# A change to a kernel

A Trainium2 kernel in raw Bass. Each change is traced through the code before it is run; then its result is given, and at the end why.

## The inputs

From the reference program:

~~~python
D_MODEL = 1024
BATCH = 1
SEQ = 128
DEPTH = 2
DEC_BATCH = 1
DEC_SEQ = 256
PAST_LEN = 128
GRID_W = 64
D_FOURIER = 256
N_FOURIER_GROUPS = 4
FOURIER_GROUP_DIM = D_FOURIER // N_FOURIER_GROUPS
NA_HEADS = 8
NA_HEAD_DIM = 64
D_NA = NA_HEADS * NA_HEAD_DIM
NA_MAX_ROWS = 8
NA_COLS = 16
NA_COL_BLOCK = 16
NA_BAND = 32
POOL_WINDOWS = (2, 4, 8, 16)
N_POOL_GROUPS = 4
D_POOL = 256
POOL_GROUP_DIM = D_POOL // N_POOL_GROUPS
D_IN = D_FOURIER + 3 * D_NA + D_POOL
IN_SPLITS = (D_FOURIER, D_FOURIER + D_NA, D_FOURIER + 2 * D_NA, D_FOURIER + 3 * D_NA)
N_BRANCHES = 3
PEER_HEADS = 8
PEER_N_KEYS = 128
PEER_N_EXPERTS = PEER_N_KEYS * PEER_N_KEYS
PEER_D_KEY = 256
PEER_TOPK = 16
TOKEN_BLOCK = 128
DENSE_BLOCK_THRESHOLD = 2048
EPS = 1e-6
NEG_INF = -1e30
kernel_name = "hybrid_dit_fnet_natten_pool_peer_step"
_drawn_inputs = setup_inputs
def setup_inputs(seed: int = 0) -> dict:
    key = jax.random.key(seed)
    ks = jax.random.split(key, 32)
    def nrm(k, shape, scale):
        return jax.random.normal(k, shape, jnp.float32) * scale
    return {
        "x_prompt": nrm(ks[0], (BATCH, SEQ, D_MODEL), 1.0),
        "x_sample": nrm(ks[1], (DEC_BATCH, DEC_SEQ, D_MODEL), 1.0),
        "cache_k": nrm(ks[2], (DEC_BATCH, DEPTH, NA_HEADS, PAST_LEN, NA_HEAD_DIM), 1.0),
        "cache_v": nrm(ks[3], (DEC_BATCH, DEPTH, NA_HEADS, PAST_LEN, NA_HEAD_DIM), 1.0),
        "c": nrm(ks[4], (DEC_BATCH, D_MODEL), 1.0),
        "c_ctx": nrm(ks[5], (D_MODEL,), 1.0),
        "w_ada": nrm(ks[6], (DEPTH, D_MODEL, 6 * D_MODEL), D_MODEL ** -0.5),
        "b_ada": nrm(ks[7], (DEPTH, 6 * D_MODEL), 0.02),
        "g_attn": 1.0 + nrm(ks[8], (DEPTH, D_MODEL), 0.02),
        "g_ffn": 1.0 + nrm(ks[9], (DEPTH, D_MODEL), 0.02),
        "w_in": nrm(ks[10], (DEPTH, D_MODEL, D_IN), D_MODEL ** -0.5),
        "w_fourier": nrm(ks[11], (DEPTH, D_FOURIER, D_MODEL), D_FOURIER ** -0.5),
        "w_pool_grp": nrm(ks[12], (DEPTH, N_POOL_GROUPS, POOL_GROUP_DIM, POOL_GROUP_DIM), POOL_GROUP_DIM ** -0.5),
        "pool_scale": 1.0 + nrm(ks[13], (DEPTH, D_POOL), 0.02),
        "w_pool": nrm(ks[14], (DEPTH, D_POOL, D_MODEL), D_POOL ** -0.5),
        "rel_bias": nrm(ks[15], (DEPTH, NA_HEADS, 2 * NA_MAX_ROWS - 1, 2 * NA_COLS - 1), 0.1),
        "w_attn": nrm(ks[16], (DEPTH, D_NA, D_MODEL), D_NA ** -0.5),
        "w_gate": nrm(ks[17], (DEPTH, D_MODEL, N_BRANCHES * D_MODEL), D_MODEL ** -0.5),
        "b_gate": nrm(ks[18], (DEPTH, N_BRANCHES * D_MODEL), 0.02),
        "w_out": nrm(ks[19], (DEPTH, D_MODEL, D_MODEL), D_MODEL ** -0.5),
        "peer_wq": nrm(ks[20], (DEPTH, D_MODEL, PEER_HEADS * PEER_D_KEY), D_MODEL ** -0.5),
        "peer_keys": nrm(ks[21], (DEPTH, PEER_HEADS, 2, PEER_N_KEYS, PEER_D_KEY // 2), (PEER_D_KEY // 2) ** -0.5),
        "peer_u": nrm(ks[22], (DEPTH, PEER_N_EXPERTS, D_MODEL), D_MODEL ** -0.5),
        "peer_v": nrm(ks[23], (DEPTH, PEER_N_EXPERTS, D_MODEL), PEER_HEADS ** -0.5),
        "g_final": 1.0 + nrm(ks[24], (D_MODEL,), 0.02),
    }
def setup_inputs(seed=0):
    import zlib
    import numpy as np
    out = dict(_drawn_inputs(seed))
    spreads = {}
    factors = {'pool_scale': 3.218, 'rel_bias': 4.103, 'b_gate': 4.513, 'g_final': 7.979, 'g_ffn': 3.432}
    for name, (base, spread) in spreads.items():
        noise = np.random.default_rng([zlib.crc32(name.encode()), seed]).standard_normal(out[name].shape)
        drawn = base * np.exp(spread * noise) if base else spread * noise
        out[name] = __import__('jax').numpy.asarray(drawn.astype(out[name].dtype))
    for name, factor in factors.items():
        out[name] = (out[name] * factor).astype(out[name].dtype)
    return out
~~~

## The kernel

This version passes the check below. Parts that the changes do not touch are left out, as marked.

~~~python
from contextlib import ExitStack
import concourse.bass as bass
from concourse import mybir
from concourse.alu_op_type import AluOpType as ALU
F32 = mybir.dt.float32
F32R = mybir.dt.float32r
U32 = mybir.dt.uint32
ACT = mybir.ActivationFunctionType
AX = mybir.AxisListType.X
P = 128
D = 1024
DEPTH = 2
TB = 3
T = TB * P
KC = D // P
HEADS = 8
DH = 64
GRID = 64
RB = 15 * 31
KEYS = 128
TOPK = 16
EPS = 1e-6
UW = 1024
HB = 512
SLOTS = 4
U_ADA = 0
U_IN = U_ADA + 6 * KC
U_GF = U_IN + 2 * KC
U_WF = U_GF + KC
U_GP = U_WF + 2
U_WP = U_GP + KC
U_GA = U_WP + 2
U_WA = U_GA + KC
U_OUT = U_WA + 4
U_Q = U_OUT + KC
U_PEER = U_Q + 2 * KC
UNITS = U_PEER + 2 * KEYS
PAIRS = UNITS // 2
assert UNITS % SLOTS == 0
C_ADA = 0
C_IN = C_ADA + 12
C_GF = C_IN + 12
C_WF = C_GF + 6
C_GP = C_WF + 6
C_WP = C_GP + 6
C_GA = C_WP + 6
C_WA = C_GA + 6
C_OUT = C_WA + 6
C_Q = C_OUT + 6
C_V = C_Q + 12
ACCS = C_V + 6
assert ACCS % 6 == 0
STEPS = HEADS * TB
X_MOD = 0
X_HT = X_MOD + 8
X_ZT = X_HT + KC
X_FC = X_ZT + 10
X_FP = X_FC + TB
X_PD = X_FP + 2
X_PY = X_PD + 2
X_ATT = X_PY + 2
X_MT = X_ATT + 3 * STEPS
X_H2 = X_MT + KC
X_QT = X_H2 + KC
X_SC = X_QT + 16
X_IT = X_SC + 12
X_G = X_IT + TB
X_U = X_G + T // 4
AUXS = X_U + KEYS
assert AUXS % 2 == 0
GT = 16
GN = 8
GGROUPS = KEYS // GN
BODY = 2 * GN
def att_order():
    order = []
    for i in range(STEPS + 2):
        order.append([(kind, j) for kind, j in (("s", i), ("t", i - 1), ("v", i - 2)) if 0 <= j < STEPS])
    return order
ATT = att_order()
ATT_USE = {}
# ... lines 82 to 84 left out
def build(nc, a, o):
    with ExitStack() as ctx:
        def sb(name, shape, dt=F32):
            return ctx.enter_context(nc.sbuf_tensor(name, shape, dt))
        def sem(name):
            return ctx.enter_context(nc.semaphore(name))
        X = sb("x", [P, TB, D])
        Z = sb("z", [P, TB, 2 * D])
        Zf = Z[:].rearrange("p t n -> p (t n)")
        XN = Zf[:, 0:TB * D].rearrange("p (t n) -> p t n", t=TB)
        HRAW = Zf[:, TB * D:2 * TB * D].rearrange("p (k t) -> p k t", k=KC)
        M = Z[:, :, 0:D]
        GCH = Zf.rearrange("p (s t n) -> p s t n", s=2, n=GN)
        LTh = sb("lt_hi", [P, KC, T], F32R)
        LTl = sb("lt_lo", [P, KC, T], F32R)
        BTh = sb("bt_hi", [P, 8, T], F32R)
        BTl = sb("bt_lo", [P, 8, T], F32R)
        raw = sb("raw", [P, SLOTS, UW])
        whi = sb("whi", [P, SLOTS, UW], F32R)
        wlo = sb("wlo", [P, SLOTS, UW], F32R)
        U = sb("u", [P, 13568])
        def part(at, n, **k):
            v = U[:, at:at + n]
            return v.rearrange(*k["r"][:1], **k["r"][1]) if "r" in k else v
        BADA = part(0, 6 * D)
        MODR = part(6 * D, 6 * D)
        GTB = part(0, TB * D, r=("p (t n) -> p t n", dict(t=TB)))
        ZFT = part(0, 2 * T, r=("p (c t) -> p c t", dict(c=2)))
        ZCS = part(768, TB * 512, r=("p (t c n) -> p t c n", dict(t=TB, c=2)))
        DT = part(2304, 2 * T, r=("p (c t) -> p c t", dict(c=2)))
        XTMP = part(0, 512)
        QT = part(3072, 4 * T, r=("p (c t) -> p c t", dict(c=4)))
        KT = part(4608, 4 * T, r=("p (c t) -> p c t", dict(c=4)))
        BIAS = part(6144, 4096, r=("p (b h n) -> p b h n", dict(b=2, h=HEADS)))
        S = part(10240, 768, r=("p (s n) -> p s n", dict(s=2)))
        PR = part(11008, 768, r=("p (s n) -> p s n", dict(s=2)))
        PT = part(11776, 768, r=("p (s k q) -> p s k q", dict(s=2, k=3)))
        KCT = part(12544, 512, r=("p (c n) -> p c n", dict(c=4)))
        VC = part(13056, 512)
        KEYT = part(0, 16 * KEYS, r=("p (h n) -> p h n", dict(h=16)))
        PQT = part(2048, 16 * T, r=("p (h t) -> p h t", dict(h=16)))
        CAND = part(2048, 2048, r=("p (h a b) -> p h a b", dict(h=HEADS, a=TOPK)))
        OH = part(4096, 2048, r=("p (h k a) -> p h k a", dict(h=HEADS, k=TOPK)))
        STG = part(4096, 4096, r=("p (s g t n) -> p s g t n", dict(s=2, g=GGROUPS, t=GT)))
        GATE2 = part(2048, 2048, r=("p (c n) -> p c n", dict(c=2)))
        SV = part(8192, 256, r=("p (h k) -> p h k", dict(h=16)))
        SI = part(8448, 256, r=("p (h k) -> p h k", dict(h=16))).bitcast(U32)
        SIF = part(8704, 256, r=("p (h q k) -> p h q k", dict(h=HEADS, q=2)))
        TOP = part(8960, 128, r=("p (h k) -> p h k", dict(h=HEADS)))
        POS = part(9088, 128, r=("p (h k) -> p h k", dict(h=HEADS))).bitcast(U32)
        PA = part(9216, 128, r=("p (h k) -> p h k", dict(h=HEADS))).bitcast(U32)
        PB = part(9344, 128, r=("p (h k) -> p h k", dict(h=HEADS))).bitcast(U32)
        PAB = part(9472, 256, r=("p (q h k) -> p q h k", dict(q=2, h=HEADS)))
        SEL = part(9728, 384, r=("p (q h k) -> p q h k", dict(q=3, h=HEADS)))
        SELf = part(9728, 384, r=("p (q m) -> p q m", dict(q=3)))
        SELT = part(10112, 3 * T, r=("p (q t) -> p q t", dict(q=3)))
        HOT = part(11264, 1024, r=("p (s q n) -> p s q n", dict(s=4, q=2)))
        ACTB = part(12288, 768, r=("p (s t) -> p s t", dict(s=2)))
        GFIN = part(0, D)
        ident = sb("ident", [P, P])
        iota = sb("iota", [P, P])
# ... lines 146 to 152 left out
        cond = sb("cond", [P, 2, KC])
# ... lines 154 to 162 left out
        acc = [ctx.enter_context(nc.psum_tensor(f"acc{i}", [P, HB], F32)) for i in range(6)]
        aux = [ctx.enter_context(nc.psum_tensor(f"aux{i}", [P, HB], F32)) for i in range(2)]
        gate_rows = nc.dram_tensor("gate_rows", (2, 2, D), F32, kind="Internal").ap()
        gmat = nc.dram_tensor("gmat", (GGROUPS, P, T * GN), F32, kind="Internal").ap()
        bias_rows = nc.dram_tensor("bias_rows", (DEPTH * HEADS, GRID, RB), F32, kind="Internal").ap()
        toeplitz = nc.dram_tensor("toeplitz", (DEPTH, GRID, HEADS, 7 * GRID), F32, kind="Internal").ap()
        pair_landed = [sem("pair_landed0"), sem("pair_landed1")]
        hi_ready = sem("hi_ready")
        lo_ready = sem("lo_ready")
        unit_used = sem("unit_used")
        acc_done = sem("acc_done")
        acc_free = sem("acc_free")
        aux_done = sem("aux_done")
        aux_free = sem("aux_free")
# ... lines 177 to 180 left out
        toeplitz_stored = sem("toeplitz_stored")
        silu_ready = sem("silu_ready")
        layer_free = sem("layer_free")
        bada_landed = sem("bada_landed")
        cols_landed = sem("cols_landed")
        cond_ready = sem("cond_ready")
        modr_ready = sem("modr_ready")
# ... lines 188 to 219 left out
        hot_ready = sem("hot_ready")
# ... lines 221 to 223 left out
        group_landed = [sem("group_landed0"), sem("group_landed1")]
        act_ready = sem("act_ready")
        w_ready = sem("w_ready")
# ... lines 227 to 229 left out
        NSTG = T // GT
        block = ctx.enter_context(nc.Block())
        def accum(use):
            return acc[use % 6]
        @block.sync
        def _(sp):
            for t, src in ((ident, "ident"), (iota, "iota"), (mask, "mask"), (dft_c, "dft_c"), (dft_p, "dft_p"),
                           (dft_s, "dft_s"), (pool_p, "pool_p"), (pool_s, "pool_s"), (cond, "cond")):
                sp.dma_start(t[:], a[src]).then_inc(const_landed, 16)
            sp.dma_start(X[:, 0, :], a["x_prompt"]).then_inc(x_landed, 16)
            sp.dma_start(X[:, 1:3, :], a["x_sample"].rearrange("(b p) n -> p b n", p=P)).then_inc(x_landed, 16)
            with sp.Fori(0, DEPTH) as l:
                def pairs(u0, u1, source):
                    for i, u in enumerate(range(u0, u1, 2)):
                        q = u // 2
                        sp.wait_ge(lo_ready, l * UNITS + u + 2)
                        sp.dma_start(raw[:, u % SLOTS:u % SLOTS + 2, :], source(i)).then_inc(pair_landed[q % 2], 16)
                def rows(w, n0):
                    v = w[bass.ds(l, 1)].rearrange("o (k s p) n -> p (o k) s n", p=P, s=2)
                    return lambda i: v[:, i, :, n0:n0 + UW]
                sp.wait_ge(layer_free, l + 1)
                sp.dma_start(BADA, a["b_ada"][bass.ds(l, 1)].to_broadcast([P, 6 * D])).then_inc(bada_landed, 16)
                sp.dma_start(gcol[:], a["gcol"][bass.ds(l, 1)].rearrange("o p s k -> (o p) s k")).then_inc(cols_landed, 16)
                sp.dma_start(pscale[:], a["pool_scale"][bass.ds(l, 1)].rearrange("o p s -> (o p) s")).then_inc(cols_landed, 16)
                for g in range(4):
                    sp.dma_start(wpg[64 * (g % 2):64 * (g % 2) + 64, g // 2, 64 * (g % 2):64 * (g % 2) + 64],
                                 a["w_pool_grp"][bass.ds(l, 1), g].rearrange("o c e -> (o c) e")).then_inc(cols_landed, 16)
                for p in range(6):
                    pairs(U_ADA + p * KC, U_ADA + (p + 1) * KC, rows(a["w_ada"], p * D))
                    if p == 3:
                        sp.wait_ge(modr_ready, l * 6 + 3)
                        for s in range(2):
                            sp.dma_start(gate_rows[0, s:s + 1, :], MODR[64 * s:64 * s + 1, 2 * D:3 * D]).then_inc(rows_stored, 16)
                pairs(U_IN, U_IN + 4, rows(a["w_in"], 0))
                sp.wait_ge(modr_ready, l * 6 + 6)
                for s in range(2):
                    sp.dma_start(gate_rows[1, s:s + 1, :], MODR[64 * s:64 * s + 1, 5 * D:6 * D]).then_inc(rows_stored, 16)
# ... lines 267 to 269 left out
                for b in range(2):
                    for r2 in range(2):
                        r = 2 * b + r2
                        sp.dma_start(BIAS[64 * r2:64 * r2 + 64, b],
                                     toeplitz[bass.ds(l, 1), :, :, (3 - r) * GRID:(7 - r) * GRID]
                                     .rearrange("o q h n -> (o q) h n")).then_inc(att_landed, 16)
                sp.dma_start(KCT, a["cache_k"][bass.ds(l, 1)].rearrange("o p c n -> (o p) c n")).then_inc(att_landed, 16)
                sp.dma_start(VC.rearrange("p (h d) -> p h d", h=HEADS),
                             a["cache_v"][bass.ds(l, 1)].rearrange("o h k d -> (o k) h d")).then_inc(att_landed, 16)
                v = a["w_in"][bass.ds(l, 1)].rearrange("o (k s p) n -> p (o k) s n", p=P, s=2)
                pairs(U_IN + 4, U_IN + 8, lambda i: v[:, i + 2, :, 0:UW])
# ... lines 281 to 286 left out
                sp.wait_ge(four_done, l + 1)
                sp.dma_start(GTB, a["b_gate"][bass.ds(l, 1), 0:1, :].to_broadcast([P, TB, D])).then_inc(bgate_landed, 16)
                wg = a["w_gate"][bass.ds(l, 1)].rearrange("o (k s p) n -> p (o k) s n", p=P, s=2)
                pairs(U_GF + 4, U_WF, lambda i: wg[:, i + 2, :, 0:UW])
# ... lines 291 to 297 left out
                sp.wait_ge(gtb_free, l * 3 + 2)
                sp.dma_start(GTB, a["b_gate"][bass.ds(l, 1), 1:2, :].to_broadcast([P, TB, D])).then_inc(bgate_landed, 16)
                pairs(U_GA + 4, U_WA, lambda i: wg[:, i + 2, :, UW:2 * UW])
                pairs(U_WA, U_OUT, rows(a["w_attn"], 0))
                sp.wait_ge(att_done, l + 1)
                for s in range(2):
                    sp.dma_start(Z[:, s, D:2 * D], gate_rows[0, s:s + 1, :].to_broadcast([P, D])).then_inc(gate1_landed, 16)
                pairs(U_OUT, U_Q, rows(a["w_out"], 0))
                pairs(U_Q, U_Q + 4, rows(a["peer_wq"], 0))
                sp.wait_ge(out_done, l + 1)
                sp.dma_start(KEYT, a["keys"][bass.ds(l, 1)].rearrange("o p h n -> (o p) h n")).then_inc(keys_landed, 16)
                wq = a["peer_wq"][bass.ds(l, 1)].rearrange("o (k s p) n -> p (o k) s n", p=P, s=2)
                pairs(U_Q + 4, U_Q + 8, lambda i: wq[:, i + 2, :, 0:UW])
# ... lines 311 to 318 left out
                    sp.wait_ge(stage_stored[s], l * (8 * NSTG) + 8 * NSTG)
                for s in range(2):
                    sp.dma_start(GATE2[:, s, :], gate_rows[1, s:s + 1, :].to_broadcast([P, D])).then_inc(gate2_landed, 16)
                with sp.Fori(0, KEYS // BODY) as i:
                    for k in range(BODY // 2):
                        n = 2 * k
                        if n % GN == 0:
                            s = n // GN
                            sp.wait_ge(w_ready, l * KEYS + i * BODY + n - (GN if s else 0) + 1)
                            sp.dma_start(GCH[:, s].rearrange("p t n -> p (t n)"),
                                         gmat[bass.ds(i * 2 + s, 1)].rearrange("o p n -> (o p) n")).then_inc(group_landed[s], 16)
                        q = U_PEER + 4 * k
                        sp.wait_ge(lo_ready, l * UNITS + i * (2 * BODY) + q + 2)
                        sp.dma_start(raw[:, 0:2, :], a["ut"][bass.ds(l * KEYS + i * BODY + n, 2)].rearrange("s p n -> p s n")).then_inc(pair_landed[0], 16)
                        sp.wait_ge(lo_ready, l * UNITS + i * (2 * BODY) + q + 4)
                        sp.dma_start(raw[:, 2:4, :], a["peer_v"][bass.ds(l * P, P), bass.ds(i * BODY + n, 2), :]).then_inc(pair_landed[1], 16)
            sp.wait_ge(layer_free, DEPTH + 1)
            sp.dma_start(GFIN, a["g_final"].to_broadcast([P, D])).then_inc(gfin_landed, 16)
            sp.wait_ge(y_ready, 1)
            sp.dma_start(o["y_prompt"], X[:, 0, :]).then_inc(y_stored, 16)
# ... lines 339 to 342 left out
        def _(pool):
            pool.sem_inc(lo_ready, SLOTS)
            pool.wait_ge(start_ready, 1)
            def root(n):
                pool.wait_ge(ms_ready, n)
                pool.tensor_tensor(rstd[:], ms[:], nhalf[:], ALU.pow).then_inc(rstd_ready, 1)
            def lo(value, slot):
                pool.wait_ge(hi_ready, value)
                pool.tensor_tensor(wlo[:, slot], raw[:, slot], whi[:, slot].bitcast(F32), ALU.subtract).then_inc(lo_ready, 1)
            with pool.Fori(0, DEPTH) as l:
                root(l * 2 + 1)
                with pool.Fori(0, (U_Q + 4) // 4) as i:
                    for s in range(SLOTS):
                        lo(l * UNITS + i * 4 + s + 1, s)
                root(l * 2 + 2)
                with pool.Fori(0, (UNITS - U_Q - 4) // 4) as i:
                    for s in range(SLOTS):
                        lo(l * UNITS + i * 4 + U_Q + 4 + s + 1, s)
            root(2 * DEPTH + 1)
        @block.scalar
        def _(act):
# ... lines 364 to 367 left out
            for n in range(DEPTH):
                for h in range(HEADS):
                    src = bass.AP(tensor=bias_rows.tensor, offset=(n * HEADS + h) * GRID * RB + 4 * 31 + 15,
                                  ap=[[RB - 1, GRID], [31, 7], [1, GRID]])
                    act.dma_start(toeplitz[n, :, h, :].rearrange("q (r k) -> q r k", r=7), src).then_inc(toeplitz_stored, 16)
            act.wait_ge(const_landed, 16 * 9)
            act.activation(cond[:], cond[:], ACT.Silu).then_inc(silu_ready, 1)
            with act.Fori(0, DEPTH) as l:
                def hi(u):
                    q = u // 2
                    act.wait_ge(pair_landed[q % 2], l * (8 * PAIRS) + 16 * (q // 2 + 1))
                    act.wait_ge(unit_used, l * UNITS + u + 1)
                    act.activation(whi[:, u % SLOTS], raw[:, u % SLOTS], ACT.Copy).then_inc(hi_ready, 1)
                for u in range(0, U_GF):
                    hi(u)
                def exps(i):
                    n = P if i % TB == 0 else T
                    act.wait_ge(s_ready, l * STEPS + i + 1)
                    if i >= 2:
                        act.wait_ge(pt_ready, l * STEPS + i - 1)
                    act.activation(PR[:, i % 2, 0:n], S[:, i % 2, 0:n], ACT.Exp, bias=nmax[:, i % 2:i % 2 + 1],
                                   accum_out=rsum[:, i % 2:i % 2 + 1]).then_inc(p_ready, 1)
                def sigmoid(g):
                    for t in range(TB):
                        act.wait_ge(gate_sum, l * 9 + 3 * g + t + 1)
                        act.activation(GTB[:, t], GTB[:, t], ACT.Sigmoid).then_inc(gate_ready, 1)
# ... lines 394 to 403 left out
                for t in range(TB):
                    act.wait_ge(top_ready, l * TB + t + 1)
                    act.activation(SEL[:, 2], SEL[:, 2], ACT.Exp).then_inc(exp_ready, 1)
                def stages(g, first):
                    for s in range(2):
                        if not first:
                            act.wait_ge(stage_stored[s], l * (8 * NSTG) + g * 16)
                        for j in range(4):
                            use = X_G + 4 * s + j
                            act.wait_ge(aux_done, l * AUXS + g * 8 + use + 1)
                            act.activation(STG[:, s, :, 4 * j:4 * j + 4, :].rearrange("p g t n -> p t g n"),
                                           aux[use % 2][:].rearrange("p (t g n) -> p t g n", t=4, n=GN), ACT.Copy)\
                               .then_inc(aux_free, 1)
                        act.drain().then_inc(stage_ready, 1)
                stages(0, True)
                with act.Fori(1, NSTG // 2) as g:
                    stages(g, False)
                with act.Fori(0, KEYS // 2) as k:
                    for j in range(4):
                        act.wait_ge(pair_landed[j // 2], l * (8 * PAIRS) + k * 16 + (4 * U_PEER + 16))
                        act.wait_ge(unit_used, l * UNITS + k * 4 + U_PEER + j + 1)
                        act.activation(whi[:, j], raw[:, j], ACT.Copy).then_inc(hi_ready, 1)
                    for j in range(2):
                        use = X_U + j
                        act.wait_ge(aux_done, l * AUXS + k * 2 + use + 1)
                        act.wait_ge(w_ready, l * KEYS + k * 2 + j + 1)
                        act.activation(ACTB[:, j], aux[use % 2][:, 0:T], ACT.Gelu_apprx_tanh).then_inc(act_ready, 1)
                        act.wait_ge(act_ready, l * KEYS + k * 2 + j + 1)
                        act.sem_inc(aux_free, 1)
        @block.tensor
        def _(pe):
            pe.sem_inc(unit_used, SLOTS)
            pe.wait_ge(const_landed, 16 * 9)
            with pe.Fori(0, DEPTH) as l:
                def unit(u, lt, chunk, use, first, last):
                    pe.wait_ge(lo_ready, l * UNITS + u + 1 + SLOTS)
                    s = u % SLOTS
                    for t in range(TB):
# ... lines 442 to 448 left out
                                               start=first and n == 0, stop=last and n == 2)
                                if last and n == 2:
                                    mm.then_inc(acc_done, 1)
                    pe.drain().then_inc(unit_used, 1)
                def bank(use):
                    pe.wait_ge(aux_free, l * AUXS + use + 1)
                    return aux[use % 2]
                pe.wait_ge(cond_ready, l + 1)
                for p in range(6):
                    for k in range(KC):
                        u = U_ADA + p * KC + k
                        pe.wait_ge(lo_ready, l * UNITS + u + 1 + SLOTS)
                        for h in range(2):
                            use = C_ADA + 2 * p + h
                            if k == 0:
                                pe.wait_ge(acc_free, l * ACCS + use + 1)
                            for n, (x, w) in enumerate(((LTh, whi), (LTh, wlo), (LTl, whi))):
                                mm = pe.matmul(accum(use)[:], x[:, k, 0:P], w[:, u % SLOTS, h * HB:(h + 1) * HB],
                                               start=(k == 0 and n == 0), stop=(k == KC - 1 and n == 2))
                            if k == KC - 1:
                                mm.then_inc(acc_done, 1)
                        pe.drain().then_inc(unit_used, 1)
                pe.wait_ge(modr_ready, l * 6 + 6)
                for n, p in enumerate((0, 1, 3, 4)):
                    for q in range(2):
                        b = bank(X_MOD + 2 * n + q)
                        for j in range(4):
                            at = p * D + (4 * q + j) * P
                            mm = pe.transpose(b[:, j * P:(j + 1) * P], MODR[:, at:at + P], ident[:])
                        mm.then_inc(aux_done, 1)
                def turn(src, base):
                    for k in range(KC):
                        b = bank(base + k)
                        for t in range(TB):
                            mm = pe.transpose(b[:, t * P:(t + 1) * P], src[:, t, k * P:(k + 1) * P], ident[:])
                        mm.then_inc(aux_done, 1)
                pe.wait_ge(xn_ready, l * 2 + 1)
                turn(XN, X_HT)
# ... lines 487 to 574 left out
                for k in range(16):
                    b = bank(X_QT + k)
                    for t in range(TB):
                        mm = pe.transpose(b[:, t * P:(t + 1) * P], Z[:, t, k * P:(k + 1) * P], ident[:])
                    mm.then_inc(aux_done, 1)
                pe.wait_ge(pqt_ready, l + 1)
                pe.wait_ge(keys_landed, l * 16 + 16)
                for t in range(TB):
                    for q in range(4):
                        b = bank(X_SC + 4 * t + q)
                        for j in range(4):
                            mm = pe.matmul(b[:, j * P:(j + 1) * P], PQT[:, 4 * q + j, t * P:(t + 1) * P], KEYT[:, 4 * q + j, :],
                                           start=True, stop=True)
                        mm.then_inc(aux_done, 1)
                for t in range(TB):
                    pe.wait_ge(sel_ready, l * TB + t + 1)
                    b = bank(X_IT + t)
                    for q in range(3):
                        mm = pe.transpose(b[:, q * P:(q + 1) * P], SELf[:, q, :], ident[:])
                    mm.then_inc(aux_done, 1)
                with pe.Fori(0, T // GT) as g:
                    for j in range(GT):
                        use = X_G + j // 4
                        if j % 4 == 0:
                            pe.wait_ge(aux_free, l * AUXS + g * (GT // 4) + use + 1)
                        pe.wait_ge(hot_ready, l * T + g * GT + j + 1)
                        mm = pe.matmul(aux[use % 2][:, (j % 4) * P:(j % 4 + 1) * P], HOT[:, j % 4, 0, :], HOT[:, j % 4, 1, :],
                                       start=True, stop=True)
                        if j % 4 == 3:
                            mm.then_inc(aux_done, 1)
                for b in range(6):
                    pe.wait_ge(acc_free, l * ACCS + C_V + b + 1)
                def experts(k, first, last):
                    for j in range(2):
                        pe.wait_ge(lo_ready, l * UNITS + k * 4 + U_PEER + j + 1 + SLOTS)
                        pe.wait_ge(aux_free, l * AUXS + k * 2 + X_U + j + 1)
                        b = aux[(X_U + j) % 2]
                        for c in range(KC):
                            for n, (w, x) in enumerate(((whi, LTh), (whi, LTl), (wlo, LTh))):
                                mm = pe.matmul(b[:, 0:T], w[:, j, c * P:(c + 1) * P], x[:, c, :],
                                               start=(c == 0 and n == 0), stop=(c == KC - 1 and n == 2))
                        mm.then_inc(aux_done, 1)
                        pe.drain().then_inc(unit_used, 1)
                    for j in range(2):
                        pe.wait_ge(lo_ready, l * UNITS + k * 4 + U_PEER + 2 + j + 1 + SLOTS)
                        pe.wait_ge(w_ready, l * KEYS + k * 2 + j + 1 + 2)
                        for t in range(TB):
                            wh, wl = (x[:, j, t * P:(t + 1) * P] for x in (BTh, BTl))
                            for n, (x, w) in enumerate(((wh, whi), (wh, wlo), (wl, whi))):
                                for h in range(2):
                                    mm = pe.matmul(accum(C_V + 2 * t + h)[:], x, w[:, 2 + j, h * HB:(h + 1) * HB],
                                                   start=(first and j == 0 and n == 0), stop=(last and j == 1 and n == 2),
                                                   skip_group_check=True)
                                    if last and j == 1 and n == 2:
                                        mm.then_inc(acc_done, 1)
                        pe.drain().then_inc(unit_used, 1)
                experts(0, True, False)
                with pe.Fori(1, KEYS // 2 - 1) as k:
                    experts(k, False, False)
                experts(KEYS // 2 - 1, False, True)
        @block.vector
        def _(dve):
# ... lines 637 to 639 left out
            dve.sem_inc(acc_free, 6)
            dve.sem_inc(aux_free, 2)
            dve.sem_inc(layer_free, 1)
            dve.sem_inc(w_ready, 2)
            dve.wait_ge(const_landed, 16 * 9)
            dve.wait_ge(x_landed, 32)
            dve.wait_ge(silu_ready, 1)
            def mean_square():
                for t in range(TB):
                    dve.tensor_tensor_reduce(XN[:, t], X[:, t], X[:, t], 1.0, 0.0, ALU.mult, ALU.add, ms[:, t:t + 1])
                dve.drain()
                dve.tensor_scalar(ms[:], ms[:], 1.0 / D, EPS, ALU.mult, ALU.add).then_inc(ms_ready, 1)
            def normalise(n):
                dve.wait_ge(rstd_ready, n)
                for t in range(TB):
                    dve.tensor_scalar(XN[:, t], X[:, t], rstd[:, t:t + 1], None, ALU.mult)
            with dve.Fori(0, DEPTH) as l:
                def bank(use):
                    dve.wait_ge(aux_done, l * AUXS + use + 1)
                    return aux[use % 2]
                def accu(use):
                    dve.wait_ge(acc_done, l * ACCS + use + 1)
                    return accum(use)
                def split(h, lo, src):
                    dve.tensor_copy(h, src)
                    dve.drain()
                    return dve.tensor_tensor(lo, src, h.bitcast(F32), ALU.subtract)
                for s in range(2):
                    src = cond[:, s, :].rearrange("p (k o) -> p k o", o=1).to_broadcast([P, KC, 64])
                    h, lo = (x[:, :, 64 * s:64 * s + 64] for x in (LTh, LTl))
                    split(h, lo, src)
                dve.drain().then_inc(cond_ready, 1)
                mean_square()
                dve.wait_ge(bada_landed, l * 16 + 16)
# ... lines 674 to 681 left out
                for n in range(4):
                    for q in range(2):
                        b = bank(X_MOD + 2 * n + q)
                        dve.tensor_copy(modc[:, n, :, 4 * q:4 * q + 4],
                                        b[:].rearrange("p (k s c) -> p s k c", k=4, s=2)[:, :, :, 0]).then_inc(aux_free, 1)
                dve.drain().then_inc(mods_done, 1)
                dve.wait_ge(cols_landed, l * 96 + 96)
# ... lines 689 to 693 left out
                def modulated(base, n):
                    for k in range(KC):
                        b = bank(base + k)
                        for s, (c0, c1) in enumerate(((0, P), (P, T))):
                            x = dve.tensor_scalar(HRAW[:, k, c0:c1], b[:, c0:c1], modc[:, 2 * n + 1, s, k:k + 1],
                                                  modc[:, 2 * n, s, k:k + 1], ALU.mult, ALU.add)
                        x.then_inc(aux_free, 1)
                    dve.drain()
                    split(LTh[:], LTl[:], HRAW[:])
                    dve.drain().then_inc(ht_ready, 1)
# ... lines 704 to 756 left out
                def probabilities(i):
                    s, n = i % 2, P if i % TB == 0 else T
                    dve.wait_ge(p_ready, l * STEPS + i + 1)
                    dve.reciprocal(rsum[:, s:s + 1], rsum[:, s:s + 1])
                    dve.drain()
                    dve.tensor_scalar(PR[:, s, 0:n], PR[:, s, 0:n], rsum[:, s:s + 1], None, ALU.mult).then_inc(pn_ready, 1)
                def gate(n, use):
                    dve.wait_ge(bgate_landed, l * 48 + 16 * (n + 1))
                    for t in range(TB):
                        for h in range(2):
                            g = GTB[:, t, h * HB:(h + 1) * HB]
                            dve.tensor_tensor(g, g, accu(use + 2 * t + h)[:], ALU.add).then_inc(acc_free, 1)
                        dve.drain().then_inc(gate_sum, 1)
# ... lines 770 to 799 left out
                def residual(use, gates):
                    for t in range(TB):
                        for h in range(2):
                            at = slice(h * HB, (h + 1) * HB)
                            dve.tensor_tensor(XTMP, accu(use + 2 * t + h)[:], gates[:, min(t, 1), at], ALU.mult).then_inc(acc_free, 1)
                            dve.drain()
                            dve.tensor_tensor(X[:, t, at], X[:, t, at], XTMP, ALU.add)
                            dve.drain()
# ... lines 808 to 827 left out
                def top16(rows):
                    for r in range(2):
                        for v, m, i in rows:
                            dve.max(m[:, 8 * r:8 * r + 8], v)
                        dve.drain()
                        for v, m, i in rows:
                            dve.max_index(i[:, 8 * r:8 * r + 8], m[:, 8 * r:8 * r + 8], v)
                        if r == 0:
                            dve.drain()
                            for v, m, i in rows:
                                dve.match_replace(v, m[:, 0:8], v, -3.0e38)
                            dve.drain()
                for t in range(TB):
# ... lines 841 to 878 left out
                    b = bank(X_IT + t)
                    dve.tensor_copy(SELT[:, :, t * P:(t + 1) * P], b[:, 0:3 * P].rearrange("p (q t) -> p q t", q=3)).then_inc(aux_free, 1)
                    dve.drain().then_inc(selt_ready, 1)
                with dve.Fori(0, T // 4) as g:
                    for j in range(4):
                        dve.wait_ge(aux_done, l * AUXS + g + X_G)
                        i1, i2, gg = (SELT[:, q, bass.ds(g * 4 + j, 1)] for q in range(3))
                        dve.tensor_scalar(HOT[:, j, 0, :], iota[:], i1, gg, ALU.is_equal, ALU.mult)
                        dve.tensor_scalar(HOT[:, j, 1, :], iota[:], i2, None, ALU.is_equal)
                        dve.drain().then_inc(hot_ready, 1)
                with dve.Fori(0, KEYS // BODY) as i:
                    for n in range(BODY):
                        j, s = n % 2, n // GN
                        if n % GN == 0:
                            dve.wait_ge(group_landed[s], l * (8 * GGROUPS) + i * 16 + 16)
                        dve.wait_ge(act_ready, l * KEYS + i * BODY + n + 1)
                        dve.tensor_tensor(ACTB[:, j], ACTB[:, j], GCH[:, s, :, n % GN], ALU.mult)
                        dve.drain()
                        dve.wait_ge(unit_used, l * UNITS + i * (2 * BODY) + U_PEER + 4 * (n // 2) - 2 + j + 1 + SLOTS)
                        split(BTh[:, j], BTl[:, j], ACTB[:, j]).then_inc(w_ready, 1)
                dve.wait_ge(gate2_landed, l * 32 + 32)
                residual(C_V, GATE2)
# ... lines 901 to 908 left out
def _constants():
    import numpy as np
    ident = np.eye(P, dtype=np.float32)
    iota = np.tile(np.arange(P, dtype=np.float32), (P, 1))
# ... lines 913 to 916 left out
    def dft(n):
        angle = 2 * np.pi * (np.outer(np.arange(n), np.arange(n)) % n) / n
        return np.cos(angle) / np.sqrt(n), np.sin(angle) / np.sqrt(n)
# ... lines 920 to 928 left out
    def pool(n):
        out = np.zeros((n, 4, n))
        for g, w in enumerate((2, 4, 8, 16)):
            for t in range(n):
                a, b = max(t - w // 2, 0), min(t + w // 2, n)
                out[a:b, g, t] = 1.0 / (b - a)
                out[t, g, t] -= 1.0
        return out
# ... lines 937 to 940 left out
_OUTS = {"y_prompt": (128, D), "y_sample": (256, D), "new_k": (DEPTH, HEADS, 128, DH), "new_v": (DEPTH, HEADS, 128, DH)}
def kernel(**inputs):
# ... lines 943 to 963 left out
    a = {k: nc.dram_tensor("in_" + k, v.shape, F32, kind="ExternalInput").ap() for k, v in arrays.items()}
    o = {k: nc.dram_tensor("out_" + k, shape, F32, kind="ExternalOutput").ap() for k, shape in _OUTS.items()}
# ... lines 966 to 970 left out
~~~

## The check

Each version is built for the chip and then run in the instruction-level simulator with its race detector on. The run must end, and the outputs must be finite and agree with the reference within bounds. A version can fail by a data race, a semaphore race, a deadlock, NaN or inf, wrong values, a read of memory that it has not written, or a refusal by the build. The simulator fills memory that was never written with NaN and refuses most reads of bytes that still belong to an earlier tile.

## Change 1, to the kernel above

~~~diff
--- before.py
+++ after.py
@@ -23,8 +23,7 @@
 UW = 1024
 HB = 512
 SLOTS = 4
-U_ADA = 0
-U_IN = U_ADA + 6 * KC
+U_IN = 0
 U_GF = U_IN + 2 * KC
 U_WF = U_GF + KC
 U_GP = U_WF + 2
@@ -36,6 +35,7 @@
 U_PEER = U_Q + 2 * KC
 UNITS = U_PEER + 2 * KEYS
 PAIRS = UNITS // 2
+USED = U_PEER + KEYS
 assert UNITS % SLOTS == 0
 C_ADA = 0
 C_IN = C_ADA + 12
@@ -108,6 +108,7 @@
             return v.rearrange(*k["r"][:1], **k["r"][1]) if "r" in k else v
         BADA = part(0, 6 * D)
         MODR = part(6 * D, 6 * D)
+        CB = part(12 * D, KC * P, r=("p (k c) -> p k c", dict(k=KC)))
         GTB = part(0, TB * D, r=("p (t n) -> p t n", dict(t=TB)))
         ZFT = part(0, 2 * T, r=("p (c t) -> p c t", dict(c=2)))
         ZCS = part(768, TB * 512, r=("p (t c n) -> p t c n", dict(t=TB, c=2)))
@@ -138,8 +139,8 @@
         SEL = part(9728, 384, r=("p (q h k) -> p q h k", dict(q=3, h=HEADS)))
         SELf = part(9728, 384, r=("p (q m) -> p q m", dict(q=3)))
         SELT = part(10112, 3 * T, r=("p (q t) -> p q t", dict(q=3)))
-        HOT = part(11264, 1024, r=("p (s q n) -> p s q n", dict(s=4, q=2)))
-        ACTB = part(12288, 768, r=("p (s t) -> p s t", dict(s=2)))
+        HOT = part(11264, 2048, r=("p (s q n) -> p s q n", dict(s=8, q=2)))
+        ACTB = part(4096, 768, r=("p (s t) -> p s t", dict(s=2)))
         GFIN = part(0, D)
         ident = sb("ident", [P, P])
         iota = sb("iota", [P, P])
@@ -181,6 +182,8 @@
         toeplitz_stored = sem("toeplitz_stored")
         silu_ready = sem("silu_ready")
         layer_free = sem("layer_free")
+        ada_landed = [sem("ada_landed0"), sem("ada_landed1")]
+        ada_used = sem("ada_used")
         bada_landed = sem("bada_landed")
         cols_landed = sem("cols_landed")
         cond_ready = sem("cond_ready")
@@ -255,11 +258,19 @@
                     sp.dma_start(wpg[64 * (g % 2):64 * (g % 2) + 64, g // 2, 64 * (g % 2):64 * (g % 2) + 64],
                                  a["w_pool_grp"][bass.ds(l, 1), g].rearrange("o c e -> (o c) e")).then_inc(cols_landed, 16)
                 for p in range(6):
-                    pairs(U_ADA + p * KC, U_ADA + (p + 1) * KC, rows(a["w_ada"], p * D))
+                    source = rows(a["w_ada"], p * D)
+                    for i in range(KC // 2):
+                        n = p * (KC // 2) + i
+                        if n < 2:
+                            sp.wait_ge(lo_ready, l * UNITS + SLOTS)
+                        else:
+                            sp.wait_ge(ada_used, l * 6 * KC + 2 * n - 2)
+                        sp.dma_start(raw[:, 2 * (n % 2):2 * (n % 2) + 2, :], source(i)).then_inc(ada_landed[n % 2], 16)
                     if p == 3:
                         sp.wait_ge(modr_ready, l * 6 + 3)
                         for s in range(2):
                             sp.dma_start(gate_rows[0, s:s + 1, :], MODR[64 * s:64 * s + 1, 2 * D:3 * D]).then_inc(rows_stored, 16)
+                sp.wait_ge(ada_used, l * 6 * KC + 6 * KC)
                 pairs(U_IN, U_IN + 4, rows(a["w_in"], 0))
                 sp.wait_ge(modr_ready, l * 6 + 6)
                 for s in range(2):
@@ -319,19 +330,26 @@
                     sp.wait_ge(stage_stored[s], l * (8 * NSTG) + 8 * NSTG)
                 for s in range(2):
                     sp.dma_start(GATE2[:, s, :], gate_rows[1, s:s + 1, :].to_broadcast([P, D])).then_inc(gate2_landed, 16)
-                with sp.Fori(0, KEYS // BODY) as i:
+                def group(g, s, used):
+                    sp.wait_ge(w_ready, l * KEYS + used + GN + 1)
+                    sp.dma_start(GCH[:, s].rearrange("p t n -> p (t n)"),
+                                 gmat[bass.ds(g, 1)].rearrange("o p n -> (o p) n")).then_inc(group_landed[s], 16)
+                def experts(i, last):
                     for k in range(BODY // 2):
                         n = 2 * k
-                        if n % GN == 0:
-                            s = n // GN
-                            sp.wait_ge(w_ready, l * KEYS + i * BODY + n - (GN if s else 0) + 1)
-                            sp.dma_start(GCH[:, s].rearrange("p t n -> p (t n)"),
-                                         gmat[bass.ds(i * 2 + s, 1)].rearrange("o p n -> (o p) n")).then_inc(group_landed[s], 16)
                         q = U_PEER + 4 * k
                         sp.wait_ge(lo_ready, l * UNITS + i * (2 * BODY) + q + 2)
                         sp.dma_start(raw[:, 0:2, :], a["ut"][bass.ds(l * KEYS + i * BODY + n, 2)].rearrange("s p n -> p s n")).then_inc(pair_landed[0], 16)
                         sp.wait_ge(lo_ready, l * UNITS + i * (2 * BODY) + q + 4)
                         sp.dma_start(raw[:, 2:4, :], a["peer_v"][bass.ds(l * P, P), bass.ds(i * BODY + n, 2), :]).then_inc(pair_landed[1], 16)
+                        if n == GN // 2:
+                            group(i * 2 + 1, 1, i * BODY)
+                        if n == BODY - GN // 2 and not last:
+                            group(i * 2 + 2, 0, i * BODY + GN)
+                group(0, 0, 0)
+                with sp.Fori(0, KEYS // BODY - 1) as i:
+                    experts(i, False)
+                experts(KEYS // BODY - 1, True)
             sp.wait_ge(layer_free, DEPTH + 1)
             sp.dma_start(GFIN, a["g_final"].to_broadcast([P, D])).then_inc(gfin_landed, 16)
             sp.wait_ge(y_ready, 1)
@@ -376,9 +394,9 @@
                 def hi(u):
                     q = u // 2
                     act.wait_ge(pair_landed[q % 2], l * (8 * PAIRS) + 16 * (q // 2 + 1))
-                    act.wait_ge(unit_used, l * UNITS + u + 1)
+                    act.wait_ge(unit_used, l * USED + max(u + 1, 3))
                     act.activation(whi[:, u % SLOTS], raw[:, u % SLOTS], ACT.Copy).then_inc(hi_ready, 1)
-                for u in range(0, U_GF):
+                for u in range(U_IN, U_GF):
                     hi(u)
                 def exps(i):
                     n = P if i % TB == 0 else T
@@ -421,15 +439,16 @@
                 with act.Fori(0, KEYS // 2) as k:
                     for j in range(4):
                         act.wait_ge(pair_landed[j // 2], l * (8 * PAIRS) + k * 16 + (4 * U_PEER + 16))
-                        act.wait_ge(unit_used, l * UNITS + k * 4 + U_PEER + j + 1)
+                        if j < 2:
+                            act.wait_ge(aux_done, l * AUXS + k * 2 + X_U + j - 1)
+                        else:
+                            act.wait_ge(unit_used, l * USED + k * 2 + U_PEER + j - 3 + SLOTS)
                         act.activation(whi[:, j], raw[:, j], ACT.Copy).then_inc(hi_ready, 1)
                     for j in range(2):
                         use = X_U + j
                         act.wait_ge(aux_done, l * AUXS + k * 2 + use + 1)
-                        act.wait_ge(w_ready, l * KEYS + k * 2 + j + 1)
+                        act.wait_ge(w_ready, l * KEYS + k * 2 + j - 1 + GN + 1)
                         act.activation(ACTB[:, j], aux[use % 2][:, 0:T], ACT.Gelu_apprx_tanh).then_inc(act_ready, 1)
-                        act.wait_ge(act_ready, l * KEYS + k * 2 + j + 1)
-                        act.sem_inc(aux_free, 1)
         @block.tensor
         def _(pe):
             pe.sem_inc(unit_used, SLOTS)
@@ -449,25 +468,26 @@
                                                start=first and n == 0, stop=last and n == 2)
                                 if last and n == 2:
                                     mm.then_inc(acc_done, 1)
-                    pe.drain().then_inc(unit_used, 1)
+                    (pe.drain() if last else mm).then_inc(unit_used, 1)
                 def bank(use):
-                    pe.wait_ge(aux_free, l * AUXS + use + 1)
+                    pe.wait_ge(aux_free, l * X_U + use + 1)
                     return aux[use % 2]
                 pe.wait_ge(cond_ready, l + 1)
                 for p in range(6):
                     for k in range(KC):
-                        u = U_ADA + p * KC + k
-                        pe.wait_ge(lo_ready, l * UNITS + u + 1 + SLOTS)
+                        n = p * KC + k
+                        q = n // 2
+                        if k % 2 == 0:
+                            pe.wait_ge(ada_landed[q % 2], l * (8 * 24) + 16 * (q // 2 + 1))
                         for h in range(2):
                             use = C_ADA + 2 * p + h
                             if k == 0:
                                 pe.wait_ge(acc_free, l * ACCS + use + 1)
-                            for n, (x, w) in enumerate(((LTh, whi), (LTh, wlo), (LTl, whi))):
-                                mm = pe.matmul(accum(use)[:], x[:, k, 0:P], w[:, u % SLOTS, h * HB:(h + 1) * HB],
-                                               start=(k == 0 and n == 0), stop=(k == KC - 1 and n == 2))
+                            mm = pe.matmul(accum(use)[:], CB[:, k, :], raw[:, n % SLOTS, h * HB:(h + 1) * HB],
+                                           start=(k == 0), stop=(k == KC - 1))
                             if k == KC - 1:
                                 mm.then_inc(acc_done, 1)
-                        pe.drain().then_inc(unit_used, 1)
+                        (mm if k < KC - 1 else pe.drain()).then_inc(ada_used, 1)
                 pe.wait_ge(modr_ready, l * 6 + 6)
                 for n, p in enumerate((0, 1, 3, 4)):
                     for q in range(2):
@@ -596,9 +616,9 @@
                     for j in range(GT):
                         use = X_G + j // 4
                         if j % 4 == 0:
-                            pe.wait_ge(aux_free, l * AUXS + g * (GT // 4) + use + 1)
-                        pe.wait_ge(hot_ready, l * T + g * GT + j + 1)
-                        mm = pe.matmul(aux[use % 2][:, (j % 4) * P:(j % 4 + 1) * P], HOT[:, j % 4, 0, :], HOT[:, j % 4, 1, :],
+                            pe.wait_ge(aux_free, l * X_U + g * (GT // 4) + use + 1)
+                            pe.wait_ge(hot_ready, l * (T // 4) + g * (GT // 4) + j // 4 + 1)
+                        mm = pe.matmul(aux[use % 2][:, (j % 4) * P:(j % 4 + 1) * P], HOT[:, j % 8, 0, :], HOT[:, j % 8, 1, :],
                                        start=True, stop=True)
                         if j % 4 == 3:
                             mm.then_inc(aux_done, 1)
@@ -607,17 +627,19 @@
                 def experts(k, first, last):
                     for j in range(2):
                         pe.wait_ge(lo_ready, l * UNITS + k * 4 + U_PEER + j + 1 + SLOTS)
-                        pe.wait_ge(aux_free, l * AUXS + k * 2 + X_U + j + 1)
+                        if first:
+                            pe.wait_ge(aux_free, l * X_U + X_U + j + 1)
+                        else:
+                            pe.wait_ge(act_ready, l * KEYS + k * 2 + j - 1)
                         b = aux[(X_U + j) % 2]
                         for c in range(KC):
                             for n, (w, x) in enumerate(((whi, LTh), (whi, LTl), (wlo, LTh))):
                                 mm = pe.matmul(b[:, 0:T], w[:, j, c * P:(c + 1) * P], x[:, c, :],
                                                start=(c == 0 and n == 0), stop=(c == KC - 1 and n == 2))
                         mm.then_inc(aux_done, 1)
-                        pe.drain().then_inc(unit_used, 1)
                     for j in range(2):
                         pe.wait_ge(lo_ready, l * UNITS + k * 4 + U_PEER + 2 + j + 1 + SLOTS)
-                        pe.wait_ge(w_ready, l * KEYS + k * 2 + j + 1 + 2)
+                        pe.wait_ge(w_ready, l * KEYS + k * 2 + j + 1 + GN + 1)
                         for t in range(TB):
                             wh, wl = (x[:, j, t * P:(t + 1) * P] for x in (BTh, BTl))
                             for n, (x, w) in enumerate(((wh, whi), (wh, wlo), (wl, whi))):
@@ -627,7 +649,7 @@
                                                    skip_group_check=True)
                                     if last and j == 1 and n == 2:
                                         mm.then_inc(acc_done, 1)
-                        pe.drain().then_inc(unit_used, 1)
+                        (pe.drain() if last and j == 1 else mm).then_inc(unit_used, 1)
                 experts(0, True, False)
                 with pe.Fori(1, KEYS // 2 - 1) as k:
                     experts(k, False, False)
@@ -640,7 +662,7 @@
             dve.sem_inc(acc_free, 6)
             dve.sem_inc(aux_free, 2)
             dve.sem_inc(layer_free, 1)
-            dve.sem_inc(w_ready, 2)
+            dve.sem_inc(w_ready, GN + 1)
             dve.wait_ge(const_landed, 16 * 9)
             dve.wait_ge(x_landed, 32)
             dve.wait_ge(silu_ready, 1)
@@ -665,9 +687,8 @@
                     dve.drain()
                     return dve.tensor_tensor(lo, src, h.bitcast(F32), ALU.subtract)
                 for s in range(2):
-                    src = cond[:, s, :].rearrange("p (k o) -> p k o", o=1).to_broadcast([P, KC, 64])
-                    h, lo = (x[:, :, 64 * s:64 * s + 64] for x in (LTh, LTl))
-                    split(h, lo, src)
+                    dve.tensor_copy(CB[:, :, 64 * s:64 * s + 64],
+                                    cond[:, s, :].rearrange("p (k o) -> p k o", o=1).to_broadcast([P, KC, 64]))
                 dve.drain().then_inc(cond_ready, 1)
                 mean_square()
                 dve.wait_ge(bada_landed, l * 16 + 16)
@@ -879,13 +900,15 @@
                     b = bank(X_IT + t)
                     dve.tensor_copy(SELT[:, :, t * P:(t + 1) * P], b[:, 0:3 * P].rearrange("p (q t) -> p q t", q=3)).then_inc(aux_free, 1)
                     dve.drain().then_inc(selt_ready, 1)
-                with dve.Fori(0, T // 4) as g:
-                    for j in range(4):
-                        dve.wait_ge(aux_done, l * AUXS + g + X_G)
-                        i1, i2, gg = (SELT[:, q, bass.ds(g * 4 + j, 1)] for q in range(3))
-                        dve.tensor_scalar(HOT[:, j, 0, :], iota[:], i1, gg, ALU.is_equal, ALU.mult)
-                        dve.tensor_scalar(HOT[:, j, 1, :], iota[:], i2, None, ALU.is_equal)
-                        dve.drain().then_inc(hot_ready, 1)
+                with dve.Fori(0, T // GT) as g:
+                    for j in range(GT):
+                        if j % 4 == 0:
+                            dve.wait_ge(aux_done, l * AUXS + g * (GT // 4) + X_G + j // 4 - 1)
+                        i1, i2, gg = (SELT[:, q, bass.ds(g * GT + j, 1)] for q in range(3))
+                        dve.tensor_scalar(HOT[:, j % 8, 0, :], iota[:], i1, gg, ALU.is_equal, ALU.mult)
+                        dve.tensor_scalar(HOT[:, j % 8, 1, :], iota[:], i2, None, ALU.is_equal)
+                        if j % 4 == 3:
+                            dve.drain().then_inc(hot_ready, 1)
                 with dve.Fori(0, KEYS // BODY) as i:
                     for n in range(BODY):
                         j, s = n % 2, n // GN
@@ -894,7 +917,7 @@
                         dve.wait_ge(act_ready, l * KEYS + i * BODY + n + 1)
                         dve.tensor_tensor(ACTB[:, j], ACTB[:, j], GCH[:, s, :, n % GN], ALU.mult)
                         dve.drain()
-                        dve.wait_ge(unit_used, l * UNITS + i * (2 * BODY) + U_PEER + 4 * (n // 2) - 2 + j + 1 + SLOTS)
+                        dve.wait_ge(unit_used, l * USED + i * BODY + U_PEER + n - 1 + SLOTS)
                         split(BTh[:, j], BTl[:, j], ACTB[:, j]).then_inc(w_ready, 1)
                 dve.wait_ge(gate2_landed, l * 32 + 32)
                 residual(C_V, GATE2)
~~~

### Trace

1. The hunks in diff order.
   - Constants: `U_ADA` goes, `U_IN = 0`, and `USED = U_PEER + KEYS` is new.
   - Buffers: `CB` is added at 12288..13312 of `U`. `HOT` grows to 8 slots, 11264..13312. `ACTB` moves to 4096..4864.
   - Semaphores: `ada_landed[2]` and `ada_used` are new.
   - Sync: w_ada goes straight to `raw` on the new semaphores. The expert loop is split, with `group` prefetched.
   - Scalar: new waits on `unit_used`, `aux_done` and `w_ready`; the `aux_free` increment is dropped.
   - Tensor: several drains become increments on `mm`. Ada matmuls read `CB` and `raw`. `aux_free` is counted per `X_U`, and experts wait on `act_ready`.
   - Vector: `w_ready` starts at GN+1, the `CB` copy replaces a split, `HOT` works in blocks of four, and the `unit_used` wait changes.

2. Constants by hand: U_GF=16, U_WF=24, U_GP=26, U_WP=34, U_GA=36, U_WA=44, U_OUT=48, U_Q=56, U_PEER=72, UNITS=328, PAIRS=164, USED=200. 328 % 4 = 0. The Pool loops run 15 and 67 trips of four, 328 units in all. Each parity of `pair_landed` gets 82·16 = 1312 = 8·PAIRS. X_G=154, X_U=250 and AUXS=378, both of the last two even. These close.

3. Is `raw` free when ada DMAs write it? The first two wait `lo_ready >= l*UNITS + SLOTS`. That is 4 at the start, and 332 in layer 1 means every `lo` of layer 0 is done; each `lo` followed its `hi`. Pair n≥2 waits for 48l+2n-2. For n=2 that is 2 units used, freeing slots 0 and 1. For n=23 it is 44, the end of pair 21. `ada_landed[n % 2]` gets 12·16 = 192 per layer, matching `l * (8 * 24)`; the PE wait for q=23 is 16·12 = 192. One DMA per parity is in flight, because the next waits for use. Then `sp.wait_ge(ada_used, l * 6 * KC + 6 * KC)` closes before w_in lands.

4. Are the ada matmuls legal and fed? `CB` and `raw` are both F32, 128 columns stationary and 512 moving, one 2 KiB bank out. `CB` is written by two `tensor_copy` calls, then `dve.drain().then_inc(cond_ready, 1)`, and PE waits on `cond_ready`. Does the `CB` region hold live data? `MODR` ends at 12288. `KCT` (12544) and `VC` (13056) are loaded after `modr_ready, l * 6 + 6`, which needs all ada accumulations. In layer 1 the earlier readers of `HOT` on PE precede the accumulations that DVE consumed in `residual(C_V, GATE2)`. Deadlock at p=3: modr 3 needs p=0..2 only, all issued. Closed.

5. Increments moved from a drain to `mm`: does completion of the last matmul cover the earlier ones? The Trainium skill's TensorE page states that MATMULs start and complete in program order. No `mm` gets two of these increments: `last`, `k == KC - 1` and `last and j == 1` all use a drain. The middle of `unit` is left out; the printed tail holds.

6. `unit_used` counts 4 + 72 + 128 = 204 after layer 0. At layer 1, `hi(0)` waits 203. That is the first down unit of k=63, which PE issues after both up units, so slots 0 and 1 are free. `hi(2)` waits 203 (slot 2 used), and `hi(3)` waits 204. In layer 0, u=4 waits 5, unit 0 done. Right.

7. Expert `hi`, j<2: k=0 waits `aux_done` 249 and 250, after the one-hot matmuls (for 249, all but the last four) and hence after the Q units. k=1, j=0 waits 251, up matmul 0 of k=0. k=63, j=1 waits 376, which is 250+126, up unit 125. The matching `wlo` is read in the same group, whose last matmul is the `wlo` one. For j=2 the wait is 72+2k+3: k=0 gives 75, unit 70 of slot 2; k=1 gives 77, the first down unit. For j=3 at k=63 it is 72+126+4 = 202, down unit 125. All match the last reader.

8. Is the aux bank free without the dropped increment? `experts(0)` waits X_U+1 and X_U+2, the stage copies of uses 248 and 249 having returned both banks. k=1 waits `act_ready` 1 and 2; k=63 waits 125 and 126, the Gelus of the same bank at k=62. In layer 1 the first `bank` wait is 251 against 252, met at once. Could PE overwrite a bank still being read by the last Gelu? `pe.wait_ge(modr_ready, l * 6 + 6)` comes first, and DVE reaches it only after waiting `act_ready` 128. The other aux waits on PE in left-out lines are not printed; the printed `bank` helper uses the new base.

9. Moved `ACTB` at 4096 lies inside `STG` slot 0. Can Gelu overwrite a stage not yet stored? Sync waits both `stage_stored[s]` at 192(l+1), then issues the expert loads, and ACT's first expert `hi` waits for `pair_landed[0]` 304, which counts the first of them (18·16+16). The Gelu follows on ACT. Ordered. `GATE2` ends at 4096 and `KEYT` at 2048, so neither touches it. The next `BADA` load waits `layer_free`, whose increment at the layer end is left out.

10. `ACTB` slot reuse: Gelu element e waits `w_ready` e-1+9. For e=0 that is 8, for e=2 it is 10 = 9 initial + element 0, for e=127 it is 135, element 125 done. DVE waits `unit_used` 72+e+3: e=2 gives 77, the down unit of element 0. e=127 gives 202, element 125. PE waits e+10, element e's split. Layer 1 adds 128 and 200. Consistent.

11. Group prefetch: slot 1 for trip i waits 16i+9, meaning 16i elements finished, so its elements 16(i-1)+8..15 are read. Slot 0 for trip i+1 waits 16i+17, elements 16i..16i+7 finished. Is there a cycle? At n=4 the wait needs elements below 16i, all issued; at n=12 it needs elements through 16i+7, and loads through 16i+13 are issued. Group 1 is issued before element 8 needs it. i=7 omits the extra load, so 8 loads per slot, 128 increments, as DVE expects. No cycle, no overwrite.

12. `HOT`: block m writes half m%2 after `aux_done` 154+m-1. m=2 waits 155, block 0's matmul. m=95 waits 248, block 93. m=0 waits 153, met earlier. `hot_ready` totals 96 per layer; PE waits m+1. Reads in `SELT` end at 11264, where `HOT` begins. The upper half's former `KCT` and `VC` users belong to attention, well before on PE and DVE.

13. `LTh` and `LTl` lose their cond writer; `modulated` writes them with `split` before `ht_ready`, so no reader gets unwritten bytes. ms and rstd paths are untouched, and the first `root` of a layer still precedes `lo` without depending on that layer's new loads.

14. The riskiest new access is the Gelu write to `ACTB` over `STG`, closed by the stage_stored → expert load → `pair_landed` chain. The second is the unsignalled aux bank at a layer's end, closed by `modr_ready`. No printed count is off by one. The remaining doubt is in left-out lines and in how strictly the detector treats `mm` completions. The forecast is a pass.

Verdict before the run: it passes the check (chance of passing: 87 in 100).

### Result

The version passed the check.

## Why change 1 passed

A near version failed with a semaphore race:

~~~text
SemaphoreRace: DVE (I-5355) increments semaphore 108:aux_free from 380 to 381 and is not ordered after PE (I-2100)'s wait for it >= 380, which can be met by Activation (I-1876) (incremented it to 380) and also by this update: on hardware the wait may pass after either.
~~~

From that version to this one:

~~~diff
--- before.py
+++ after.py
@@ -450,6 +450,4 @@
                         act.wait_ge(w_ready, l * KEYS + k * 2 + j - 1 + GN + 1)
                         act.activation(ACTB[:, j], aux[use % 2][:, 0:T], ACT.Gelu_apprx_tanh).then_inc(act_ready, 1)
-                        act.wait_ge(act_ready, l * KEYS + k * 2 + j + 1)
-                        act.sem_inc(aux_free, 1)
         @block.tensor
         def _(pe):
@@ -473,5 +471,5 @@
                     (pe.drain() if last else mm).then_inc(unit_used, 1)
                 def bank(use):
-                    pe.wait_ge(aux_free, l * AUXS + use + 1)
+                    pe.wait_ge(aux_free, l * X_U + use + 1)
                     return aux[use % 2]
                 pe.wait_ge(cond_ready, l + 1)
@@ -619,5 +617,5 @@
                         use = X_G + j // 4
                         if j % 4 == 0:
-                            pe.wait_ge(aux_free, l * AUXS + g * (GT // 4) + use + 1)
+                            pe.wait_ge(aux_free, l * X_U + g * (GT // 4) + use + 1)
                             pe.wait_ge(hot_ready, l * (T // 4) + g * (GT // 4) + j // 4 + 1)
                         mm = pe.matmul(aux[use % 2][:, (j % 4) * P:(j % 4 + 1) * P], HOT[:, j % 8, 0, :], HOT[:, j % 8, 1, :],
@@ -630,5 +628,8 @@
                     for j in range(2):
                         pe.wait_ge(lo_ready, l * UNITS + k * 4 + U_PEER + j + 1 + SLOTS)
-                        pe.wait_ge(aux_free, l * AUXS + k * 2 + X_U + j + 1)
+                        if first:
+                            pe.wait_ge(aux_free, l * X_U + X_U + j + 1)
+                        else:
+                            pe.wait_ge(act_ready, l * KEYS + k * 2 + j - 1)
                         b = aux[(X_U + j) % 2]
                         for c in range(KC):
~~~

The change could most easily have broken at `aux_free`, which two engines increment. In the near version, Activation ended each expert with `act.sem_inc(aux_free, 1)`, so layer 0 closed at 2 + 378 = 380. The last layer-0 wait on PE was for 376 + 1 + 1 = 378. In layer 1, `bank` for use 1 waits for 380. Activation's last increment meets it, and DVE's `modc` copy of use 0 gives 381 with nothing ordering it after that wait or after Activation's last increment. That is the message's pair.

The older kernel had the same increments. There, w_ada went through Activation's `hi` and Pool's `lo` before PE reached `bank`, so `lo_ready` placed Activation's last increment first. Direct w_ada loads remove that chain. `modr_ready` does not replace it, because DVE waits for the Gelu's `act_ready`, not for the later `sem_inc`.

The passing version stops at 2 + 250 = 252. In layer 0, `pe.wait_ge(aux_free, l * X_U + X_U + j + 1)` with j = 1 already observes 252. The layer-1 wait for 252 is therefore settled before DVE makes 253, and `act_ready` guards the expert banks.

The rule comes from the message: a wait must not be open to a second update that nothing orders after it or after the increments that it counted.

The trace in hindsight. The forecast was right. Step 8 came nearest: it found 252 after layer 0, the waits for 251 and 252 in `experts(0)`, and `act_ready` 1, 2, 125 and 126 for the banks. It asked only whether a bank is overwritten and whether the value is reached. It never asked which increments can meet the use-1 wait for 252, and it missed that the direct w_ada loads drop the Activation-to-PE order. Steps 5, 8 and 9 noted left-out lines. The pass settles, for the simulator, step 14's doubt about increments on `mm`; it settles nothing about the chip.

To carry over. When a change takes an engine out of a chain of waits, recheck each semaphore that this engine and another both increment: unless the waiting engine already observes the value, the second engine's next increment must be ordered after the wait or after the first engine's last increment that the wait counted, here across the layer boundary.
